# Layer 0 feed-forward schedule: slot windows of the seven-product units, and which of them read operand sums prepared in DRAM

A Trainium2 kernel in Tile, reviewed for correctness before it was run.

## The reference

~~~python
import jax
import jax.numpy as jnp
from jax import lax
import numpy as np
D_MODEL = 2048
BATCH = 1
SEQ = 256
DEPTH = 2
GRID_W = 64
POOL_WINDOWS = (2, 4, 8, 16)
POOL_GROUPS = 4
POOL_GROUP_W = D_MODEL // 16
POOL_W = POOL_GROUPS * POOL_GROUP_W
ATT_HEAD_DIM = 128
ATT_HEADS = (D_MODEL - POOL_W) // ATT_HEAD_DIM
ATT_KV_HEADS = 4
ATT_GROUP = ATT_HEADS // ATT_KV_HEADS
Q_W = ATT_HEADS * ATT_HEAD_DIM
KV_W = ATT_KV_HEADS * ATT_HEAD_DIM
Q_BLOCK = 128
ROPE_THETA = 10000.0
AB_IN_W = POOL_W + Q_W + 2 * KV_W
AB_OUT_W = POOL_W + Q_W
MLSTM_HEADS = 8
MLSTM_HEAD_DIM = D_MODEL // MLSTM_HEADS
MLSTM_W = MLSTM_HEADS * MLSTM_HEAD_DIM
MLSTM_CHUNK = 64
C_IN_W = 4 * MLSTM_W + 4 * MLSTM_HEADS
FORGET_BIAS = 3.0
D_FF = 5632
CONV_WIDTH = 3
NORM_EPS = 1e-6
kernel_name = "hybrid_pool_gqa_mlstm_convffn_encoder"
def rms_norm(x, g):
    xf = x.astype(jnp.float32)
    y = xf * lax.rsqrt(jnp.mean(xf * xf, axis=-1, keepdims=True) + NORM_EPS)
    return (y * g.astype(jnp.float32)).astype(x.dtype)
def axial_rope(seq_len):
    rows = seq_len // GRID_W
    row = jnp.repeat(jnp.arange(rows), GRID_W).astype(jnp.float32)
    col = jnp.tile(jnp.arange(GRID_W), rows).astype(jnp.float32)
    half = ATT_HEAD_DIM // 2
    inv = 1.0 / (ROPE_THETA ** (jnp.arange(0, half, 2, dtype=jnp.float32) / half))
    a_r = row[:, None] * inv[None, :]
    a_c = col[:, None] * inv[None, :]
    ang = jnp.concatenate([a_r, a_r, a_c, a_c], axis=-1)
    return jnp.cos(ang)[:, None, :], jnp.sin(ang)[:, None, :]
def apply_rope(x, cos, sin):
    xf = x.astype(jnp.float32)
    half = ATT_HEAD_DIM // 2
    quarter = ATT_HEAD_DIM // 4
    def rot(z):
        return jnp.concatenate([-z[..., quarter:], z[..., :quarter]], axis=-1)
    rotated = jnp.concatenate([rot(xf[..., :half]), rot(xf[..., half:])], axis=-1)
    return (xf * cos + rotated * sin).astype(x.dtype)
def multiscale_pool(u, pool_w, pool_scale):
    b, s, _ = u.shape
    uf = u.astype(jnp.float32).reshape(b, s, POOL_GROUPS, POOL_GROUP_W)
    cs = jnp.concatenate(
        [jnp.zeros((b, 1, POOL_GROUPS, POOL_GROUP_W), jnp.float32), jnp.cumsum(uf, axis=1)], axis=1
    )
    t = jnp.arange(s)
    means = []
    for gi, w in enumerate(POOL_WINDOWS):
        lo = jnp.clip(t - w // 2, 0, s)
        hi = jnp.clip(t + w // 2, 0, s)
        csg = cs[:, :, gi]
        window_sum = jnp.take(csg, hi, axis=1) - jnp.take(csg, lo, axis=1)
        means.append(window_sum / (hi - lo).astype(jnp.float32)[None, :, None])
    pooled = jnp.stack(means, axis=2) - uf
    y = jnp.einsum("bsgc,gcd->bsgd", pooled, pool_w.astype(jnp.float32))
    y = y.reshape(b, s, POOL_W) * pool_scale.astype(jnp.float32)
    return y.astype(u.dtype)
def blocked_gqa(q, k, v):
    b, s, _, _ = q.shape
    nb = s // Q_BLOCK
    scale = ATT_HEAD_DIM ** -0.5
    qb = q.reshape(b, nb, Q_BLOCK, ATT_KV_HEADS, ATT_GROUP, ATT_HEAD_DIM).transpose(1, 0, 2, 3, 4, 5)
    def one_block(q_blk):
        scores = jnp.einsum("bqkgd,bskd->bkgqs", q_blk, k).astype(jnp.float32) * scale
        probs = jax.nn.softmax(scores, axis=-1).astype(v.dtype)
        return jnp.einsum("bkgqs,bskd->bqkgd", probs, v)
    out = lax.map(one_block, qb)
    return out.transpose(1, 0, 2, 3, 4, 5).reshape(b, s, Q_W)
def mlstm_one_direction(q, k, v, i_pre, f_pre):
    b, h, s, d = q.shape
    L = MLSTM_CHUNK
    nc = s // L
    def chunks(z):
        return jnp.moveaxis(z.reshape((b, h, nc, L) + z.shape[3:]), 2, 0)
    logf = jax.nn.log_sigmoid(f_pre)
    mask = jnp.tril(jnp.ones((L, L), dtype=bool))
    def step(carry, inp):
        c_st, n_st, m_st = carry
        qc, kc, vc, ic, lfc = inp
        bcum = jnp.cumsum(lfc, axis=-1)
        dmat = bcum[..., :, None] - bcum[..., None, :] + ic[..., None, :]
        dmat = jnp.where(mask, dmat, -jnp.inf)
        m_inter = bcum + m_st[..., None]
        m_t = jnp.maximum(m_inter, jnp.max(dmat, axis=-1))
        w = jnp.exp(dmat - m_t[..., None])
        a_inter = jnp.exp(m_inter - m_t)
        scores = jnp.einsum("bhtd,bhsd->bhts", qc, kc) * w
        num = jnp.einsum("bhts,bhse->bhte", scores, vc) + a_inter[..., None] * jnp.einsum(
            "bhtd,bhde->bhte", qc, c_st
        )
        den = jnp.sum(scores, axis=-1) + a_inter * jnp.einsum("bhtd,bhd->bht", qc, n_st)
        h_out = num / jnp.maximum(jnp.abs(den), jnp.exp(-m_t))[..., None]
        b_last = bcum[..., -1]
        g_s = b_last[..., None] - bcum + ic
        m_next = jnp.maximum(b_last + m_st, jnp.max(g_s, axis=-1))
        decay = jnp.exp(b_last + m_st - m_next)
        ws = jnp.exp(g_s - m_next[..., None])
        c_new = decay[..., None, None] * c_st + jnp.einsum("bhs,bhsd,bhse->bhde", ws, kc, vc)
        n_new = decay[..., None] * n_st + jnp.einsum("bhs,bhsd->bhd", ws, kc)
        return (c_new, n_new, m_next), h_out
    init = (
        jnp.zeros((b, h, d, d), jnp.float32),
        jnp.zeros((b, h, d), jnp.float32),
        jnp.zeros((b, h), jnp.float32),
    )
    _, hs = lax.scan(step, init, (chunks(q), chunks(k), chunks(v), chunks(i_pre), chunks(logf)))
    return jnp.moveaxis(hs, 0, 2).reshape(b, h, s, d)
def mlstm_mixer(h, w_in, b_gate, h_norm, w_out):
    b, s, _ = h.shape
    proj = h @ w_in
    def heads(z):
        return z.reshape(b, s, MLSTM_HEADS, MLSTM_HEAD_DIM).transpose(0, 2, 1, 3).astype(jnp.float32)
    q = heads(proj[..., :MLSTM_W]) * (MLSTM_HEAD_DIM ** -0.5)
    k = heads(proj[..., MLSTM_W:2 * MLSTM_W])
    v = heads(proj[..., 2 * MLSTM_W:3 * MLSTM_W])
    o_gate = jax.nn.sigmoid(proj[..., 3 * MLSTM_W:4 * MLSTM_W].astype(jnp.float32))
    gates = proj[..., 4 * MLSTM_W:].astype(jnp.float32) + b_gate.astype(jnp.float32)
    gates = gates.reshape(b, s, 4, MLSTM_HEADS).transpose(2, 0, 3, 1)
    h_fw = mlstm_one_direction(q, k, v, gates[0], gates[1])
    def flip(z):
        return jnp.flip(z, axis=2)
    h_bw = flip(mlstm_one_direction(flip(q), flip(k), flip(v), flip(gates[2]), flip(gates[3])))
    hsum = (h_fw + h_bw).transpose(0, 2, 1, 3)
    hn = hsum * lax.rsqrt(jnp.mean(hsum * hsum, axis=-1, keepdims=True) + NORM_EPS)
    hn = hn * h_norm.astype(jnp.float32).reshape(MLSTM_HEADS, MLSTM_HEAD_DIM)
    y = (hn.reshape(b, s, MLSTM_W) * o_gate).astype(h.dtype)
    return y @ w_out
def conv_ffn(x, w_up, conv_w, conv_b, w_down):
    u = x @ w_up
    up = jnp.pad(u, ((0, 0), (1, 1), (0, 0)))
    c = conv_w.astype(u.dtype)
    u = c[0] * up[:, :-2] + c[1] * up[:, 1:-1] + c[2] * up[:, 2:] + conv_b.astype(u.dtype)
    gate, val = jnp.split(u, 2, axis=-1)
    return (jax.nn.silu(gate) * val) @ w_down
def setup_inputs(seed: int = 0) -> dict:
    key = jax.random.key(seed)
    ks = jax.random.split(key, 20)
    n_even = (DEPTH + 1) // 2
    n_odd = DEPTH // 2
    f32 = jnp.float32
    def dense(k, shape, fan_in):
        return jax.random.normal(k, shape, f32) * (fan_in ** -0.5)
    def gain(k, shape):
        return 1.0 + 0.02 * jax.random.normal(k, shape, f32)
    x = jax.random.normal(ks[0], (BATCH, SEQ, D_MODEL), f32)
    norm_mix = gain(ks[1], (DEPTH, D_MODEL))
    norm_ffn = gain(ks[2], (DEPTH, D_MODEL))
    w_in_ab = dense(ks[3], (n_even, D_MODEL, AB_IN_W), D_MODEL)
    pool_w = dense(ks[4], (n_even, POOL_GROUPS, POOL_GROUP_W, POOL_GROUP_W), POOL_GROUP_W)
    pool_scale = gain(ks[5], (n_even, POOL_W))
    q_norm = gain(ks[6], (n_even, ATT_HEAD_DIM))
    k_norm = gain(ks[7], (n_even, ATT_HEAD_DIM))
    w_out_ab = dense(ks[8], (n_even, AB_OUT_W, D_MODEL), AB_OUT_W)
    w_in_c = dense(ks[9], (n_odd, D_MODEL, C_IN_W), D_MODEL)
    gate_base = jnp.array([0.0, FORGET_BIAS, 0.0, FORGET_BIAS], f32)[None, :, None]
    b_gate_c = (gate_base + 0.1 * jax.random.normal(ks[10], (n_odd, 4, MLSTM_HEADS), f32)).reshape(
        n_odd, 4 * MLSTM_HEADS
    )
    h_norm_c = gain(ks[11], (n_odd, MLSTM_W))
    w_out_c = dense(ks[12], (n_odd, MLSTM_W, D_MODEL), MLSTM_W)
    w_up = dense(ks[13], (DEPTH, D_MODEL, 2 * D_FF), D_MODEL)
    conv_w = dense(ks[14], (DEPTH, CONV_WIDTH, 2 * D_FF), CONV_WIDTH)
    conv_b = 0.02 * jax.random.normal(ks[15], (DEPTH, 2 * D_FF), f32)
    w_down = dense(ks[16], (DEPTH, D_FF, D_MODEL), D_FF)
    return {
        "x": x,
        "norm_mix": norm_mix,
        "norm_ffn": norm_ffn,
        "w_in_ab": w_in_ab,
        "pool_w": pool_w,
        "pool_scale": pool_scale,
        "q_norm": q_norm,
        "k_norm": k_norm,
        "w_out_ab": w_out_ab,
        "w_in_c": w_in_c,
        "b_gate_c": b_gate_c,
        "h_norm_c": h_norm_c,
        "w_out_c": w_out_c,
        "w_up": w_up,
        "conv_w": conv_w,
        "conv_b": conv_b,
        "w_down": w_down,
    }
def reference(x, norm_mix, norm_ffn, w_in_ab, pool_w, pool_scale, q_norm, k_norm, w_out_ab,
              w_in_c, b_gate_c, h_norm_c, w_out_c, w_up, conv_w, conv_b, w_down):
    b, s, _ = x.shape
    cos, sin = axial_rope(s)
    for layer in range(DEPTH):
        h = rms_norm(x, norm_mix[layer])
        if layer % 2 == 0:
            e = layer // 2
            proj = h @ w_in_ab[e]
            u = proj[..., :POOL_W]
            q = proj[..., POOL_W:POOL_W + Q_W].reshape(b, s, ATT_HEADS, ATT_HEAD_DIM)
            k = proj[..., POOL_W + Q_W:POOL_W + Q_W + KV_W].reshape(b, s, ATT_KV_HEADS, ATT_HEAD_DIM)
            v = proj[..., POOL_W + Q_W + KV_W:].reshape(b, s, ATT_KV_HEADS, ATT_HEAD_DIM)
            q = apply_rope(rms_norm(q, q_norm[e]), cos, sin)
            k = apply_rope(rms_norm(k, k_norm[e]), cos, sin)
            pool_out = multiscale_pool(u, pool_w[e], pool_scale[e])
            att_out = blocked_gqa(q, k, v)
            mixed = jnp.concatenate([pool_out, att_out], axis=-1) @ w_out_ab[e]
        else:
            o = layer // 2
            mixed = mlstm_mixer(h, w_in_c[o], b_gate_c[o], h_norm_c[o], w_out_c[o])
        x = x + mixed
        x = x + conv_ffn(rms_norm(x, norm_ffn[layer]), w_up[layer], conv_w[layer], conv_b[layer], w_down[layer])
    return x
_drawn_inputs = setup_inputs
def setup_inputs(seed=0):
    import zlib
    import numpy as np
    out = dict(_drawn_inputs(seed))
    spreads = {}
    factors = {'pool_scale': 4.151,
     'q_norm': 8.0,
     'k_norm': 8.0,
     'h_norm_c': 23.05,
     'norm_ffn': 3.138,
     'conv_b': 3.208}
    for name, (base, spread) in spreads.items():
        noise = np.random.default_rng([zlib.crc32(name.encode()), seed]).standard_normal(out[name].shape)
        drawn = base * np.exp(spread * noise) if base else spread * noise
        out[name] = jnp.asarray(drawn.astype(out[name].dtype))
    for name, factor in factors.items():
        out[name] = (out[name] * factor).astype(out[name].dtype)
    return out
~~~

## The kernel before

This version passed the check below.

Parts that the change does not touch are left out, as marked.

~~~python
from contextlib import ExitStack
import numpy as np
import concourse.bass as bass
import concourse.tile as tile
from concourse import mybir
from concourse._compat import with_exitstack
F32 = mybir.dt.float32
F32R = mybir.dt.float32r
AF = mybir.ActivationFunctionType
ALU = mybir.AluOpType
AX = mybir.AxisListType
PSUM = bass.MemoryType.PSUM
P = 128
D = 2048
S = 256
KT = D // P
GRID_W = 64
THETA = 10000.0
EPS = 1e-6
HD = 128
HEADS = 12
KVH = 4
GROUP = HEADS // KVH
WINDOWS = (2, 4, 8, 16)
MH = 8
MD = 256
DFF = 5632
FT = DFF // P
FCH = [4, 8, 8, 8, 8, 8]
CH = 8
NEG = -1.0e30
NGATE = 96 + 8
WARM = 5
ATT_PARTS = [[4 + h for h in range(8)], [0, 1, 2, 3], [4 + h for h in range(8, 12)]]
ML_PARTS = [list(range(12)), list(range(12, 16))]
NG = 4 * KT
NB = D // 512
C_ID = 0
C_ONE = C_ID + P
C_CONV = C_ONE + P
C_PSC = C_CONV + 2 * 88 * 4
C_HN = C_PSC + 4
NC_ALL = C_HN + 16
A_QN = 0
A_COS = A_QN + 512
A_PW = A_COS + 512
A_INV = A_PW + 512
NC_ATT = A_INV + 1024
M_MSK = 0
M_BG = M_MSK + 512
NC_ML = M_BG + 1
class Stream:
# ... lines 53 to 64 left out
    def load(self, pieces=1):
# ... lines 66 to 68 left out
        w = self.home(i, True).tile([P, CH * P], F32, tag="w", name=f"w{i}")
# ... lines 70 to 87 left out
    def made_tile(self, key):
        if key not in self.made:
            self.made[key] = self.dpool.tile([P, 2048], F32, tag=f"G{key}", name=f"G{key}")
        return self.made[key]
    def make_step(self, key, full, part, src):
        pin, sync, add = self.tc.keep_in_program_order, self.nc.sync, self.nc.gpsimd
        G = self.made_tile(key)
# ... lines 95 to 121 left out
    def split(self, then=None):
# ... lines 123 to 125 left out
        hl = self.home(i, False).tile([P, 2, CH * P], F32R, tag="hl", name=f"hl{i}")
# ... lines 127 to 181 left out
def trunk(ctx: ExitStack, tc: tile.TileContext, gx, xT, xn, call, catt, cml, weights, make, out):
    nc = tc.nc
    v, a, g, pe = nc.vector, nc.scalar, nc.gpsimd, nc.tensor
    def pool(name, bufs, **kw):
        return ctx.enter_context(tc.tile_pool(name=name, bufs=bufs, **kw))
# ... lines 187 to 196 left out
    cst = cp.tile([P, NC_ALL], F32, tag="call", name="cst")
    gcol = cp.tile([P, NG], F32, tag="gcol", name="gcol")
    a_x = actp.tile([P, KT, S], F32, tag="B1", name="xT")
    x = xp.tile([P, 2, D], F32, tag="x", name="x")
    made = pool("made", 1, space=bass.MemoryType.DRAM)
    st = Stream(tc, wp, sp, made, weights, make, 5, 2)
    gx0 = actp.tile([P, NG + 2 * S], F32, tag="B0", name="gx0")
# ... lines 204 to 222 left out
    def rsqrt(ss, n, scale, name):
        t = smp.tile([P, n], F32, tag=f"rv{n}", name=f"rv_{name}")
        v.tensor_scalar(t, ss, scale, EPS, ALU.mult, ALU.add)
        y = smp.tile([P, n], F32, tag=f"ry{n}", name=f"ry_{name}")
        g.tensor_tensor(y, t, mhalf[:, :n], ALU.pow)
        e = smp.tile([P, n], F32, tag=f"re{n}", name=f"re_{name}")
# ... lines 229 to 233 left out
    mhalf = cp.tile([P, 8], F32, tag="mhalf", name="mhalf")
# ... lines 235 to 237 left out
    wps = psp.tile([P, 512], F32, tag="ps", name="wps")
    wact = smp.tile([P, 8], F32, tag="qss", name="wact")
# ... lines 240 to 242 left out
    class Norm:
        def __init__(self, n):
            self.n = n
            self.xx = actp.tile([P, KT, 2, S], F32R, tag="A", name=f"xx{n}")
            self.ss = smp.tile([P, 2, NB], F32, tag="nss", name=f"nss{n}")
# ... lines 248 to 254 left out
        def block(self, b):
            for k in (4 * b, 4 * b + 2):
                tr = psp.tile([P, 2, S], F32, tag="ps", name=f"xt{self.n}_{k}")
# ... lines 258 to 275 left out
        def squares(self, b):
            for t in range(2):
                sq = sm1.tile([P, 512], F32, tag="sq", name=f"sq{self.n}_{b}{t}")
                a.activation(sq, x[:, t, b * 512 : b * 512 + 512], AF.Square, accum_out=self.ss[:, t, b : b + 1])
        def finish(self):
            n = self.n
            yield from wv.wait(lambda: self.blocks == NB)
            s2 = smp.tile([P, 2], F32, tag="nsum", name=f"nsum{n}")
# ... lines 284 to 286 left out
            if n % 2 == 0:
                rr = dram.tile([2, P], F32, tag="rr", name=f"rr{n}")
                g.dma_start(rr.rearrange("t p -> p t"), self.rcol)
                R = sm1.tile([P, S], F32, tag="R", name=f"R{n}")
# ... lines 291 to 293 left out
            dg = sm1.tile([P, 2 * P + 16], F32, tag="dg", name=f"dg{n}")[:, : 2 * P]
# ... lines 295 to 298 left out
            pr = psp.tile([P, 512], F32, tag="ps", name=f"npr{n}")
            mm(pr[:, 0:S], ones, dg.rearrange("p a b -> p (a b)"), True, True)
            R = sm1.tile([P, S], F32, tag="R", name=f"R{n}")
            v.tensor_copy(R, pr[:, 0:S])
            self.R = R
    def stat_group(act, kts, name):
        ps = mmp.tile([P, 2, 2, S], F32, tag="mm", name=name)
# ... lines 306 to 336 left out
    def mov_group(act, name, width=512, before=None, after=None):
        ps = mmp.tile([P, 2, 512 if width > 256 else width], F32, tag="mm", name=name)
# ... lines 339 to 356 left out
    def gather(tp, ps, name):
        tb = tp.tile([P, 2, S], F32, tag="tb", name=f"tb_{name}")
# ... lines 359 to 367 left out
    def out_proj(cat, norm, name, parts, ready):
        pss = [mmp.tile([P, 2, 512], F32, tag="mm", name=f"op{name}_{i}") for i in range(2)]
# ... lines 370 to 373 left out
        for b in range(NB):
            if b >= 2:
                ps = mmp.tile([P, 2, 512], F32, tag="mm", name=f"op{name}_{b}")
# ... lines 377 to 381 left out
    def attention_layer(norm, nxt):
        with ExitStack() as es:
            def lp(name, bufs):
                return es.enter_context(tc.tile_pool(name=name, bufs=bufs, reuse_waits="tile"))
# ... lines 386 to 389 left out
            tab = kp.tile([P, 4, 2, P], F32, tag="tab", name="tab")
            def block(ps, ti, dst, name):
                rot = tp.tile([P, 2, 512], F32, tag="rot", name=f"rot_{name}")
                ss = smp.tile([P, 8], F32, tag="qss", name=f"qss_{name}")
                sq = sm1.tile([P, 512], F32, tag="sq", name=f"hsq_{name}")[:, :P]
# ... lines 395 to 398 left out
                for t in range(2):
                    t2 = t1p.tile([P, 512], F32, tag=f"qt2{t}", name=f"qt2_{name}{t}")
# ... lines 401 to 430 left out
                for h2 in range(2):
                    if name != "k":
                        yield from wv.take("qt")
                    tr = psp.tile([P, 2, S], F32, tag="ps", name=f"tr_{name}{h2}")
# ... lines 435 to 447 left out
            def head(h, qt, hh, kt, vt, rq):
                yield from wv.take("pr")
                kv = h // GROUP
                sc = psp.tile([P, 2, S], F32, tag="ps", name=f"sc{h}")
# ... lines 452 to 457 left out
                mx = smp.tile([P, 2], F32, tag="mx", name=f"mx{h}")
# ... lines 459 to 461 left out
                pr = tp.tile([P, 2, S], F32, tag="pr", name=f"pr{h}")
                sm = smp.tile([P, 2], F32, tag="sm", name=f"sm{h}")
# ... lines 464 to 474 left out
                tr = psp.tile([P, 2, S], F32, tag="ps", name=f"ptr{h}")
# ... lines 476 to 478 left out
                pt = tp.tile([P, 2, 2, S], F32R, tag="pt", name=f"pt{h}")
# ... lines 480 to 484 left out
                ov = psp.tile([P, 2, S], F32, tag="ps", name=f"ov{h}")
# ... lines 486 to 524 left out
            kt = kp.tile([P, 2, 4, S], F32R, tag="kt", name="kt")
            vt = kp.tile([P, 2, 2, 512], F32R, tag="vt", name="vt")
            def k_block(ps):
                yield from block(ps, 2, lambda h2: kt[:, :, 2 * h2 : 2 * h2 + 2, :], "k")
            def q_block(ps, qb, gap):
                yield from wv.wait(lambda: qb == 0 or f"q{qb - 1}" in done)
                qt = []
                def dst(i):
                    qt.append(tp.tile([P, 2, 2, S], F32R, tag="qt", name=f"qt{qb}{i}"))
                    return qt[i]
                rq = yield from block(ps, 0, dst, f"q{qb}")
                rs = smp.tile([P, 8], F32, tag="rs", name=f"rs{qb}")
# ... lines 537 to 541 left out
            def pool_group(ps, g2):
                if g2 == 0:
                    pw = tp.tile([P, 4, P], F32, tag="rot", name="pw")
                    a.dma_start(pw.rearrange("p g d -> p (g d)"), catt[:, A_PW : A_PW + 512])
                    inv = tp.tile([P, 4, S], F32, tag="rot", name="inv")
# ... lines 547 to 552 left out
                pad = tp.tile([P, 2, S + 16], F32, tag="q0", name=f"pad{g2}")
                for j in range(2):
# ... lines 555 to 562 left out
                    while n < w:
                        nx = t1p.tile([P, S + 16], F32, tag=(f"w{j}", f"qt2{j}")[n.bit_length() % 2],
# ... lines 565 to 573 left out
                py = psp.tile([P, 2, S], F32, tag="ps", name=f"py{g2}")
# ... lines 575 to 583 left out
            kc = tp.tile([P, A_PW], F32, tag="rot", name="katt")
# ... lines 585 to 596 left out
            catb.extend(actp.tile([P, 8, 2, S], F32R, tag=f"B{i}", name=f"cat{i}") for i in range(2))
# ... lines 598 to 603 left out
            vf = tp.tile([P, 2, 512], F32, tag="rot", name="vf")
# ... lines 605 to 621 left out
    def mlstm_layer(norm, nxt):
        with ExitStack() as es:
            def lp(name, bufs):
                return es.enter_context(tc.tile_pool(name=name, bufs=bufs, reuse_waits="tile"))
            kp, tp, t1p = lp("ml_c", 1), lp("ml_t", 2), lp("ml_1", 1)
            kc = kp.tile([P, NC_ML], F32, tag="kc", name="kml")
            a.dma_start(kc, cml)
            catb = [actp.tile([P, 8, 2, S], F32R, tag=f"B{i}", name=f"mcat{i}") for i in range(2)]
# ... lines 630 to 633 left out
            gd = es.enter_context(tc.tile_pool(name="ml_d", bufs=1, space=bass.MemoryType.DRAM)).tile(
                [40, S], F32, tag="gd", name="gd")
            gate = []
            def gates(ps):
                gn = t1p.tile([P, 2, P], F32, tag="arg", name="gn")
# ... lines 639 to 644 left out
                tr = psp.tile([P, S], F32, tag="ps", name="gtr")[:NGATE]
                for t in range(2):
                    pe.transpose(tr[:, t * P : t * P + P], gn[:, t, :NGATE], ident)
                pre = kp.tile([NGATE, S], F32, tag="pre", name="pre")
                v.tensor_scalar_add(pre, tr, kc[:NGATE, M_BG : M_BG + 1])
                ra = t1p.tile([40, 4, S], F32, tag="og", name="rows_a")
                rb = t1p.tile([40, 4, S], F32, tag="at", name="rows_b")
# ... lines 652 to 668 left out
                gr = kp.tile([40, S], F32, tag="gr", name="gr")
# ... lines 670 to 672 left out
                cols = psp.tile([P, 2, 2, 40], F32, tag="ps", name="cols")
# ... lines 674 to 678 left out
                mc = kp.tile([P, 2, 8, 2, 2], F32, tag="mc", name="mc")
# ... lines 680 to 684 left out
            def scaled(ps, name, scale):
                u = gather(tp, ps, name)
                v.scalar_tensor_tensor(u, u, scale, bc(norm.R, 2), ALU.mult, ALU.mult)
                r = tp.tile([P, 2, 2, S], F32R, tag=name[0] + "hl", name=f"hl_{name}")
# ... lines 689 to 697 left out
            def head(h, q, kk, vt, hh):
                yield from wv.wait(lambda: gate)
                gr, mc = gate
                G = t1p.tile([P, 2, S], F32, tag="G", name=f"G{h}")
# ... lines 702 to 704 left out
                arg = t1p.tile([P, 6 * P], F32, tag="arg", name=f"arg{h}")
# ... lines 706 to 710 left out
                qk = psp.tile([P, 2, S], F32, tag="ps", name=f"qk{h}")
# ... lines 712 to 717 left out
                den = smp.tile([P, 4], F32, tag="den", name=f"den{h}")
# ... lines 719 to 721 left out
                r = smp.tile([P, 4], F32, tag="denr", name=f"denr{h}")
# ... lines 723 to 725 left out
                A = t1p.tile([P, 2, S], F32, tag="Amat", name=f"A{h}")
# ... lines 727 to 732 left out
                tr = psp.tile([P, 2, S], F32, tag="ps", name=f"atr{h}")
# ... lines 734 to 736 left out
                at = t1p.tile([P, 2, 2, S], F32R, tag="at", name=f"at{h}")
# ... lines 738 to 740 left out
                av = psp.tile([P, 2, MD], F32, tag="ps", name=f"av{h}")
# ... lines 742 to 748 left out
                ss = smp.tile([P, 2], F32, tag="hss", name=f"hss{h}")
                hn = tp.tile([P, 2, MD], F32, tag="hn", name=f"hn{h}")
# ... lines 751 to 756 left out
            def gated(ps, heads):
                og = t1p.tile([P, 2, len(heads) * MD], F32, tag="og", name=f"og{heads[0]}")
# ... lines 759 to 761 left out
                for i, h in enumerate(heads):
# ... lines 763 to 771 left out
                    tr = psp.tile([P, 2, S], F32, tag="ps", name=f"htr{h}")
# ... lines 773 to 784 left out
            for hp in range(MH // 2):
                vf = t1p.tile([P, 2, 512], F32, tag="vf", name=f"mvf{hp}")
# ... lines 787 to 794 left out
                vt = t1p.tile([P, 2, 2, 512], F32R, tag="vt", name=f"mvt{hp}")
                a.copy(vt[:, 0], vf)
                v.tensor_sub(vt[:, 1], vf, vt[:, 0].bitcast(F32))
                if hp == 0:
                    nrcol = kp.tile([P, 2], F32, tag="nrcol", name="nrcol")
# ... lines 800 to 809 left out
    def ffn_layer(layer, norm, nxt):
        with ExitStack() as es:
            def lp(name, bufs):
                return es.enter_context(tc.tile_pool(name=name, bufs=bufs, reuse_waits="tile"))
# ... lines 814 to 820 left out
            def tail(u, f, gt, i):
                y = tp.tile([P, 2, S], F32, tag="y", name=f"y{layer}_{f}")
# ... lines 823 to 834 left out
            def up(f, gt, i):
                ps = mmp.tile([P, 2, 2, S], F32, tag="mm", name=f"up{layer}_{f}")
# ... lines 837 to 844 left out
            def sums():
                vv = actp.tile([P, 2, KT // 2, S], F32, tag="B1", name=f"v{layer}")
# ... lines 847 to 856 left out
                    v.tensor_add(s3, a11, a21)
                    yield 3.0
                    v.scalar_tensor_tensor(s2, s1, -1.0, a11, ALU.mult, ALU.subtract)
                    v.tensor_sub(s4, s3, a12)
                    v.tensor_sub(s4, s4, a22)
                    yield 4.0
                    for j in range(4):
                        hi, lo = (sx[:, j, 4 * h : 4 * h + 4, i, :] for i in range(2))
                        a.copy(hi, raw[:, j])
                        v.tensor_sub(lo, raw[:, j], hi.bitcast(F32))
                        yield 2.0
            def product(bank, act, w, c, first, last):
                (xh, xl), (wh, wl) = act, (w[:, j, c : c + 512] for j in range(2))
                mm(bank, xh, wh, first, False)
                mm(bank, xh, wl, False, False)
                mm(bank, xl, wh, False, last)
                wv.tick(0.68)
            def block_of(k, t):
                return [norm.xx[:, k, j, t * P : t * P + P] for j in range(2)]
            def sum_of(j, p):
                return [sx[:, j, p, i, :] for i in range(2)]
            def quads(fs, c, i0, name):
                def bank(j):
                    return psp.tile([P, 512], F32, tag="ps", name=f"p{j}_{name}")
                def part(j):
                    return cp1.tile([P, 512], F32, tag=f"c{j}", name=f"c{j}_{name}")
                m = KT // 2
                r0, r1 = norm.rcol[:, 0:1], norm.rcol[:, 1:2]
                for p in range(m):
                    ends = p == 0, p == m - 1
                    if p == 0:
                        wv.until(lambda: not late)
                        late.update((0, 2))
                    hl = st.next()
                    if p == 0:
                        b1, b5 = bank(1), bank(5)
                    product(b1, block_of(2 * p, 0), hl, 0, *ends)
                    product(b5, sum_of(0, p), hl, 512, *ends)
                    yield
                    hl = st.next()
                    if p == 0:
                        b6, b4 = bank(6), bank(4)
                    product(b6, sum_of(1, p), hl, 0, *ends)
                    product(b4, block_of(2 * p + 1, 1), hl, 512, *ends)
                    if p == m - 1:
                        c12, c21, c22 = part(12), part(21), part(22)
                        a.activation(c12, b1, AF.Copy, scale=n0)
                        a.activation(c21, b1, AF.Copy, scale=r1)
                        a.activation(c22, b5, AF.Copy, scale=r1)
                        v.scalar_tensor_tensor(c12, b6, n0, c12, ALU.mult, ALU.add)
                    yield
                for p in range(m):
                    hl = st.next()
                    product(b5, sum_of(3, p), hl, 512, False, p == m - 1)
                    product(b6, sum_of(2, p), hl, 0, False, p == m - 1)
                    if p == m - 1:
                        v.scalar_tensor_tensor(c21, b6, r1, c21, ALU.mult, ALU.add)
                        v.tensor_add(c22, c22, c21)
                        v.scalar_tensor_tensor(c21, b4, r1, c21, ALU.mult, ALU.subtract)
                        v.scalar_tensor_tensor(c12, b5, n0, c12, ALU.mult, ALU.add)
                    yield
                    if p % 2:
                        hl = st.next()
                        for n in range(2):
                            product(b1, block_of(2 * (p - 1 + n) + 1, 0), hl, n * 512, False, p - 1 + n == m - 1)
                        if p == m - 1:
                            c11 = part(11)
                            a.activation(c11, b1, AF.Copy, scale=r0)
                            gt = g_of(c)
                            wv.add(finish(c12, c22, fs[2:], gt, i0 + 2, name), 3.0)
                            wv.add(finish(c11, c21, fs[:2], gt, i0, name), 11.0)
                        yield
            def finish(top, bottom, fs, gt, i0, name):
                for n, f in enumerate(fs):
                    tr = psp.tile([P, 2, S], F32, tag="ps", name=f"tr{layer}_{f}")
                    for j in range(2):
                        for t, src in enumerate((top, bottom)):
                            c = (2 * j + n) * P
                            pe.transpose(tr[:, j, t * P : t * P + P], src[:, c : c + P], ident)
                    u = tp.tile([P, 2, S], F32, tag="tb", name=f"tb_{layer}_{f}")
                    a.copy(u, tr)
                    tail(u, f, gt, i0 + n)
                    yield 4.0
                late.discard(i0 % 4)
            def down_end(gt, b, kts):
                parts = [(0, 0, 512), (1, 0, 512)]
                pss = [psp.tile([P, 512], F32, tag="ps", name=f"end{i}") for i in range(2)]
                n = len(kts)
                def terms(i, k, hl):
                    t, c0, c1 = parts[i]
                    ps = pss[i][:, : c1 - c0]
                    wh, wl = (hl[:, j, k % 2 * 512 + c0 : k % 2 * 512 + c1] for j in range(2))
                    xh, xl = (gt[:, k, j, t * P : t * P + P] for j in range(2))
                    mm(ps, xh, wh, k == kts[0], False)
                    mm(ps, xh, wl, False, False)
                    mm(ps, xl, wh, False, k == kts[-1])
                for k in kts[:-2]:
                    if k % 2 == 0:
                        hl = st.next()
                    for i in range(2):
                        terms(i, k, hl)
                hl = st.next()
                for i, (t, c0, c1) in enumerate(parts):
                    for k in kts[-2:]:
                        terms(i, k, hl)
                    xs = x[:, t, b * 512 + c0 : b * 512 + c1]
                    v.tensor_add(xs, xs, pss[i][:, : c1 - c0])
                    nc.sync.dma_start(out[:, t, b * 512 + c0 : b * 512 + c1], xs)
            def down(c, gt, b):
                kts = list(range(FCH[c]))
                last = c == len(FCH) - 1
                if last and nxt is None and b == NB - 1:
                    down_end(gt, b, kts)
                    return
                ps = mmp.tile([P, 2, 512], F32, tag="mm", name=f"dn{layer}_{c}_{b}")
                for k in range(0, len(kts), 2):
                    mov_part(ps, lambda k: gt[:, k], kts[k : k + 2], k == 0, k == len(kts) - 2)
                    if k < len(kts) - 2:
                        yield
                residual(ps, b)
                if last and nxt is None:
                    nc.sync.dma_start(out[:, :, b * 512 : b * 512 + 512], x[:, :, b * 512 : b * 512 + 512])
                elif last:
                    nxt.add(b)
                yield
            wv.add(norm.finish(), 4.0)
            sx = xsp.tile([P, 4, KT // 2, 2, P], F32R, tag="sx", name=f"sx{layer}")
            n0 = xsp.tile([P, 64], F32, tag="n0", name=f"n0_{layer}")[:, 0:1]
            def sums_ready():
                yield from wv.wait(lambda: norm.R is not None)
                v.tensor_scalar_mul(n0, norm.rcol[:, 0:1], -1.0)
                yield from sums()
            wv.add(sums_ready(), 14.0)
            st.la, st.sa, st.more = 7, 3, (lp(f"fw{layer}", 1), lp(f"fh{layer}", 1), st.at + len(_ffn_plan(layer)))
            gts, run, late = {}, {}, set()
            def g_of(c):
                if c not in gts:
                    gts[c] = actp.tile([P, 8, 2, S], F32R, tag=f"B{c % 2}", name=f"g{layer}_{c}")
                return gts[c]
            for step in _ffn_plan(layer):
                kind, c = step[:2]
                key = step[:3]
                if key not in run:
                    f0 = sum(FCH[:c])
                    run[key] = (up(f0 + step[2], g_of(c), step[2]) if kind == "n" else
                                down(c, gts[c], step[2]) if kind == "d" else
                                quads([f0 + 4 * step[2] + j for j in range(4)], c, 4 * step[2], f"{layer}_{c}{step[2]}"))
                next(run[key], None)
            for e in run.values():
                assert next(e, None) is None
            st.la, st.sa, st.more = 5, 2, None
    norms = [Norm(0), None]
    norms[1] = Norm(1)
    attention_layer(norms[0], norms[1])
    norms.append(Norm(2))
    ffn_layer(0, norms[1], norms[2])
    norms.append(Norm(3))
    mlstm_layer(norms[2], norms[3])
    ffn_layer(1, norms[3], None)
def _stat(w, kts):
    k = len(kts)
    t = w.reshape(k, P, 2, P)[:, :, :, :]
    return t.reshape(k // 4, 4, P, 2, P).transpose(0, 2, 1, 3, 4).reshape(k // 4, P, CH * P)
def _mov(w):
    return w.reshape(-1, 2, P, 512).transpose(0, 2, 1, 3).reshape(-1, P, CH * P)
def _out_chunks(w, parts):
    t = w.reshape(KT, P, D)
    def some(kts, c):
        return _mov(t[kts][:, :, c : c + 512].reshape(len(kts) * P, 512))
    out = [some(kts, c) for kts in parts for c in (0, 512)]
    return np.concatenate(out + [some(sum(parts, []), c) for c in range(1024, D, 512)])
def _att_chunks(w_in, w_out):
    pool_w, q_w = 512, HEADS * HD
    cols = [pool_w + q_w, pool_w, pool_w + q_w + 512, pool_w + 512, pool_w + 1024]
    a = [_mov(w_in[:, c : c + 512]) for c in cols]
    a += [_stat(w_in[:, c : c + 256], range(KT)) for c in (0, 256)]
    return np.concatenate(a), _out_chunks(w_out, ATT_PARTS)
def _ml_chunks(w_in, w_out):
    a = []
    for hp in range(MH // 2):
        c = 2 * D + hp * 512
        a.append(_mov(w_in[:, c : c + 512]) if hp else _stat(w_in[:, c + MD : c + 512], range(KT)))
        for h in (2 * hp, 2 * hp + 1):
            for part in (0, 1):
                c = part * D + h * MD
                a.append(_stat(w_in[:, c : c + 256], range(KT)))
        wo = w_in[:, 3 * D + hp * 512 : 3 * D + hp * 512 + 512]
        a.append(_mov(wo))
    return np.concatenate(a), _out_chunks(w_out, ML_PARTS)
def _up_chunks(w):
    t = w.reshape(KT // 4, 4, P, 2, FT, P)
    return np.ascontiguousarray(t.transpose(4, 0, 2, 1, 3, 5)).reshape(FT * (KT // 4), P, CH * P)
def _down_chunks(w):
    out, k0 = [], 0
    for n in FCH:
        rows = w[k0 * P : (k0 + n) * P]
        out += [_mov(rows[:, c : c + 512]) for c in range(0, D, 512)]
        k0 += n
    return np.concatenate(out)
UNITS = (
    ((1, 1, 17, 39, 2), (2, 1, 46, 64, 2), (3, 1, 71, 99, 0), (4, 1, 106, 128, 2), (5, 1, 135, 157, 2)),
    ((1, 1, 17, 39, 2), (2, 1, 46, 67, 2), (3, 1, 74, 97, 2), (4, 1, 104, 128, 2), (5, 1, 135, 157, 2)),
)
def _ffn_plan(layer):
    slots = []
    for c, n in enumerate(FCH):
        fill = [("n", c, i) for i in range(n) if not any(u[0] == c and u[1] == i // 4 for u in UNITS[layer])]
        if c:
            per = len(fill) // NB
            fill = sum(([*fill[per * b : per * b + per], ("d", c - 1, b)] for b in range(NB)), [])
            if c == 2 and any(u[:2] == (1, 1) for u in UNITS[layer]):
                fill = [fill[i] for i in (0, 2, 1, 4, 3, 6, 5, 7)]
        for e in fill:
            slots += [e] * (4 if e[0] == "n" else FCH[e[1]] // 2)
    here = [[] for _ in slots]
    m = KT // 2
    for c, h, lo, hi, _ in UNITS[layer]:
        one, two = 2 * m, m + m // 2
        step = (hi - lo - 3) / (one + two)
        for k in range(one + two):
            here[int(lo + k * step + (3 if k >= one else 0))].append(("s", c, h))
    plan = []
    for e, extra in zip(slots, here):
        plan += [e] + extra
    for b in range(NB):
        plan += [("d", len(FCH) - 1, b)] * (FCH[-1] // 2)
    return plan
def _quad_chunks(w, units):
    four, last = [], []
    for c, h, *_ in units:
        f = sum(FCH[:c]) + 4 * h
        t = w.reshape(KT // 2, 2, P, 2, FT, P)[:, :, :, :, f : f + 4]
        t = t.reshape(KT // 2, 2, P, 2, 2, 2, P).transpose(0, 1, 4, 2, 3, 5, 6).reshape(KT // 2, 2, 2, P, 512)
        b11, b12, b21, b22 = (t[:, k, n] for k in range(2) for n in range(2))
        four.append(np.concatenate([b11, b12, b22, b21], axis=2))
        last.append(np.concatenate([b21[0::2], b21[1::2]], axis=2))
    return [np.ascontiguousarray(np.stack(e)) for e in (four, last)]
def _ffn_order(layer, up, dn, four, last):
    pos, seq = {}, []
    m = KT // 2
    d0 = [sum(FCH[:c]) // 2 * NB for c in range(len(FCH))]
    for step in _ffn_plan(layer):
        kind, c, i = step
        n = pos.get(step, 0)
        pos[step] = n + 1
        if kind == "n":
            seq.append(up[(sum(FCH[:c]) + i) * 4 + n])
        elif kind == "d":
            seq.append(dn[d0[c] + i * (FCH[c] // 2) + n])
        else:
            u = [e[:2] for e in UNITS[layer]].index((c, i))
            made = UNITS[layer][u][4]
            if n >= 2 * m and (n - 2 * m) % 3 == 2:
                seq.append(last[u, (n - 2 * m) // 3])
                continue
            at = n // 2 if n < 2 * m else (n - 2 * m) // 3 * 2 + (n - 2 * m) % 3
            q, key = four[u, at], f"{layer}{c}{i}_{at}"
            if n >= 2 * m:
                seq.append(("made", ((key, 1, 2), q[:, 1024:1536])) if made == 1 else ("left", q[:, 512:1536]))
            elif n % 2:
                seq.append(("made", ((key, 2, 4),)) if made else ("chain", q[:, 1024:2048]))
            else:
                seq.append(("made", (q[:, 0:512], (key, 0, 1))) if made else ("sum", q[:, 0:1024]))
    return seq
def _pairs(layer, four):
    return [(f"{layer}{c}{h}_{p}", made == 1, four[u, p]) for u, (c, h, _, _, made) in enumerate(UNITS[layer]) if made
            for p in range(KT // 2)]
def _make_steps(make, pairs, places):
    for (key, full, q), (at, gap) in zip(pairs, places):
        for part in range(4):
            make.setdefault(at + part * gap, []).append((key, full, part, q))
def _constants():
    rows = S // GRID_W
    row = np.repeat(np.arange(rows), GRID_W).astype(np.float32)
    col = np.tile(np.arange(GRID_W), rows).astype(np.float32)
    half = HD // 2
    inv = (1.0 / (np.float32(THETA) ** (np.arange(0, half, 2, dtype=np.float32) / np.float32(half)))).astype(np.float32)
    ar, ac = row[:, None] * inv[None, :], col[:, None] * inv[None, :]
    ang = np.concatenate([ar, ar, ac, ac], axis=-1).astype(np.float32)
    cos, sin = np.cos(ang), np.sin(ang)
    sign = np.tile(np.repeat(np.array([-1.0, 1.0], np.float32), 32), 2)
    sin = sin * sign[None, :]
    cs = np.stack([cos.reshape(2, P, HD), sin.reshape(2, P, HD)])
    cs = cs.transpose(2, 0, 1, 3).reshape(P, 512).astype(np.float32)
    t = np.arange(S)
    cnt = np.stack([np.clip(t + w // 2, 0, S) - np.clip(t - w // 2, 0, S) for w in WINDOWS])
    invc = np.broadcast_to((np.float32(1.0) / cnt.astype(np.float32)).reshape(1, -1), (P, 4 * S))
    i = np.arange(P)
    low = np.where(i[None, :] <= i[:, None], 0.0, NEG).astype(np.float32)
    up = np.where(i[None, :] >= i[:, None], 0.0, NEG).astype(np.float32)
    z = np.zeros((P, P), np.float32)
    masks = np.concatenate([z, low, up, z], axis=1)
    return cs, invc, masks
def kernel(**inputs):
    import concourse.bacc as _bacc
    from concourse.bass_utils import run_bass_kernel_spmd as _run
    f32 = np.float32
    i = {k: np.ascontiguousarray(val) for k, val in inputs.items()}
    cs, invc, masks = _constants()
    def per_part(vec):
        return vec.reshape(-1, P).T
    gains = np.concatenate(
        [per_part(i[n][l]) for l in range(2) for n in ("norm_mix", "norm_ffn")], axis=1)
    conv = []
    for l in range(2):
        parts = [per_part(i["conv_w"][l, j]) for j in range(3)] + [per_part(i["conv_b"][l])]
        conv.append(np.stack(parts, axis=2).reshape(P, 88 * 4))
    call = np.concatenate(
        [np.eye(P, dtype=f32), np.ones((P, P), f32)] + conv
        + [per_part(i["pool_scale"][0]), per_part(i["h_norm_c"][0])], axis=1)
    assert call.shape[1] == NC_ALL
    def rolled(vec):
        return vec.reshape(2, 2, 32)[:, ::-1].reshape(HD)
    def rep(vec):
        return np.broadcast_to(vec.reshape(1, -1), (P, vec.size))
    qn, kn = i["q_norm"][0], i["k_norm"][0]
    catt = np.concatenate(
        [rep(qn), rep(rolled(qn)), rep(kn), rep(rolled(kn)), cs,
         i["pool_w"][0].transpose(1, 0, 2).reshape(P, 512), invc], axis=1)
    assert catt.shape[1] == NC_ATT
    bgate = np.zeros((2, 2, 32), f32)
    bgate[:, :, :MH] = i["b_gate_c"][0].reshape(2, 2, MH).transpose(1, 0, 2)
    cml = np.concatenate([masks, bgate.reshape(P, 1)], axis=1)
    wgate = i["w_in_c"][0][:, 4 * D :].reshape(KT, P, 2, 2, MH).transpose(1, 0, 3, 2, 4).reshape(P, KT, 32)
    wv0 = i["w_in_c"][0][:, 2 * D : 2 * D + MD].reshape(KT, P, MD).transpose(1, 0, 2)
    m_g = np.concatenate([wv0, wgate], axis=2).reshape(P, KT * (MD + 32))
    a_in, a_out = _att_chunks(i["w_in_ab"][0], i["w_out_ab"][0])
    m_in, m_out = _ml_chunks(i["w_in_c"][0], i["w_out_c"][0])
    xT = i["x"][0].T.reshape(KT, P, S).transpose(1, 0, 2)
    arrays = {
        "gx": np.concatenate([gains, xT[:, 0:2].reshape(P, 2 * S)], axis=1), "xT": xT[:, 2:],
        "xn": i["x"][0].reshape(2, P, D).transpose(1, 0, 2),
        "call": call, "catt": catt, "cml": cml, "m_g": m_g,
        "a_in": a_in, "a_out": a_out, "m_in": m_in, "m_out": m_out,
    }
    for l in range(2):
        arrays[f"up{l}"] = _up_chunks(i["w_up"][l])
        arrays[f"dn{l}"] = _down_chunks(i["w_down"][l])
        arrays[f"q{l}"], arrays[f"b{l}"] = _quad_chunks(i["w_up"][l], UNITS[l])
    arrays = {k: np.ascontiguousarray(val) for k, val in arrays.items()}
    nc = _bacc.Bacc("TRN2", target_bir_lowering=False, num_devices=1)
    t = {k: nc.dram_tensor(f"in_{k}", val.shape, F32, kind="ExternalInput").ap() for k, val in arrays.items()}
    o = nc.dram_tensor("out", (P, 2, D), F32, kind="ExternalOutput").ap()
    def chunks(name):
        return [t[name][j] for j in range(arrays[name].shape[0])]
    def ffn(l):
        return _ffn_order(l, chunks(f"up{l}"), chunks(f"dn{l}"), t[f"q{l}"], t[f"b{l}"])
    n = 3 * (MD + 32)
    vg = [t["m_g"][:, c : min(c + n, m_g.shape[1])] for c in range(0, m_g.shape[1], n)]
    pairs = [_pairs(l, t[f"q{l}"]) for l in range(2)]
    att, ml = chunks("a_in") + chunks("a_out"), vg + chunks("m_in") + chunks("m_out")
    weights = att + ffn(0)
    places = [[(24 + 13 * k // 2, 3) for k in range(10)] + [(90 + 31 * k // 3, 5) for k in range(22)]]
    at = len(weights) + len(ml)
    places.append([(at - 236 + 14 * k, 7) for k in range(6)] + [(at - 152 + 9 * k, 4) for k in range(17)]
                  + [(at + 5 + 12 * k, 6) for k in range(17)])
    make = {}
    for l in range(2):
        _make_steps(make, pairs[l], places[l])
    weights = weights + ml + ffn(1)
    with tile.TileContext(nc, schedule_with_timeline_sim=True) as tc:
        trunk(tc, t["gx"], t["xT"], t["xn"], t["call"], t["catt"], t["cml"], weights, make, o)
    r = _run(nc, [{f"in_{k}": val for k, val in arrays.items()}], core_ids=[0])
    y = r.results[0]["out"]
    return np.ascontiguousarray(y.transpose(1, 0, 2)).reshape(1, S, D)
~~~

## The change

Each layer's feed-forward up-projection runs some groups of four feature tiles as seven-product block units, interleaved with ordinary up and down steps. The edit re-times layer 0. Unit 3 now takes its weight sums ready-made from DRAM and fits in the shorter window 71 to 90, while unit 4 forms its sums on the fly over the longer window 97 to 128. Unit 5 starts one slot later, and the number of prepared units stays at four, so the background preparation schedule is kept.

~~~diff
--- before.py
+++ after.py
@@ -1053,9 +1053,9 @@
         out += [_mov(rows[:, c : c + 512]) for c in range(0, D, 512)]
         k0 += n
     return np.concatenate(out)
 UNITS = (
-    ((1, 1, 17, 39, 2), (2, 1, 46, 64, 2), (3, 1, 71, 99, 0), (4, 1, 106, 128, 2), (5, 1, 135, 157, 2)),
+    ((1, 1, 17, 39, 2), (2, 1, 46, 64, 2), (3, 1, 71, 90, 2), (4, 1, 97, 128, 0), (5, 1, 136, 157, 2)),
     ((1, 1, 17, 39, 2), (2, 1, 46, 67, 2), (3, 1, 74, 97, 2), (4, 1, 104, 128, 2), (5, 1, 135, 157, 2)),
 )
 def _ffn_plan(layer):
     slots = []
~~~

## The check

The check is the build for the chip, then a run in the instruction-level simulator with its race detector on. The run must end, and the outputs must be finite and agree with the reference within bounds. The ways it can end:

A. it passes
B. a data race: two accesses to the same memory (SBUF, PSUM or DRAM) that nothing orders, a PSUM bank conflict among them
C. a semaphore race: a wait that different increments can meet, or an increment or clear that is not ordered with a wait and can change what the wait sees
D. deadlock or hang: instructions wait on each other for ever, whether the build finds the cycle, the simulator stops, or the run times out
E. NaN or inf turns up in an output or on the way
F. wrong values: finite, but they differ from the reference by more than the check allows
G. a read of memory that was never written or still holds another tile's data, or an access out of bounds
H. the build refuses the kernel: no space, an operand or instruction that the hardware rules do not allow, or a check of the builder such as low-precision accumulation
I. the chip stops the program with an error

## The review, before the run

The edit changes only `UNITS[0]`. That table drives `_ffn_plan` (order), `_ffn_order` (how each chunk is fetched) and `_pairs` (which sums `make_step` writes to the DRAM tiles `G{key}`). The list `places`, which says when each sum is made, is untouched.

**Safe: counts.** Four units are still made, so `_pairs` yields 32 entries against 10 + 22 places. Each unit still issues 28 steps. The slot total stays 168, and every unit's indices fall inside it.

**Safe: activation tiles.** `g_of(4)` reuses B0 from c=2. The last `("d", 2, 3)` is at slots 100–103 and the first `("n", 4, 0)` at 104. Unit 4 starts at 97 but asks for `g_of(c)` only at its end. Unit 3 ends near slot 89 and `("d", 3, 0)` comes at 108, which is more slack than before.

**Safe: PSUM and partial sums.** `wv.until(lambda: not late)` still separates one unit's `finish` from the next unit's banks and `c11`..`c22` tiles. The gap from unit 3 to unit 4 is about 8 slots, similar to the other gaps.

**Safe: unit 4 without prepared sums.** Its step is (128-97-3)/28 = 1.0, against 25/28 for the old unmade unit. "sum" and "chain" chunks therefore lie about as far apart as before. Numerics are the same algorithm.

**Doubtful: made before loaded.** The attention section holds 48 + 32 = 80 chunks, so ffn(0) starts at stream index 80. Units 1 and 2 put 56 extra steps ahead of unit 3, so its step k has stream index 137 + s_k + k. Here s_k = int(71 + 16k/28) for k < 16.

Pair p is fetched at k = 2p, as columns `(key, 0, 1)`, and at k = 2p+1, as `(key, 2, 4)`. Unit 3's pairs are now entries 16..23 of `_pairs`. They get `(90 + 31 * k // 3, 5)` with k = 6..13, and the four parts run at at, at+5, at+10 and at+15.

| p | fetched at | parts made at |
|---|---|---|
| 0 | 208, 209 | 152 … 167 |
| 4 | 220, 222 | 193, 198, 203, 208 |
| 5 | 223, 225 | 203, 208, 213, 218 |
| 6 | 226, 228 | 214, 219, 224, 229 |
| 7 | 230, 231 | 224, 229, 234, 239 |

Pair 6's last part comes one index after its final fetch. Pair 7 still has two parts to make when both its fetches are past. Loads also run ahead of use: `st.la, st.sa, st.more = 7, 3, ...`. If make steps follow the consuming index, pair 5 is marginal too and pair 7 may be fetched before any part is made.

In the old table these same places served unit 4, first fetched at index 271 with p=7 at 294. Everything was then made by 239. Unit 2's tightest pair is made by 156 and fetched at 176. Unit 5 is made by 322 and used from about 330. Only unit 3 breaks.

**What that does.** Tile's dependency tracking follows program order. A load placed before the store that fills those columns gets no read-after-write edge; the later store merely waits for the load. Each `G{key}` has its own tag in a DRAM pool with `bufs=1`, so no earlier contents mask the problem. The load reads bytes never written, which the simulator fills with NaN. The result is an unwritten read, or the NaN it brings if only that is reported.

No race is expected, because the write-after-read is tracked. No wait cycle appears, because the order is consistent. `Stream.load` and the code that runs `make` are not shown. To pass, make steps would have to run well ahead of their stated index, and nothing visible suggests that.

Least trust: unit 3's pairs 6 and 7 against the unchanged `places`.

Chances: A 6%, B 3%, C 1%, D 4%, E 26%, F 4%, G 48%, H 7%, I 1%.

Forecast: G

## The result

The version gave wrong values.

~~~text
output 0 (1, 256, 2048): relative error 5.252e-01 (under 2e-2 is asked for); farthest at (0, 221, 401): 54.9963493347168 for 8.848281860351562
~~~

## Why

The edit changes one table. In `UNITS[0]`, unit 3 becomes a prepared unit (last field 2), starting at slot 71. Unit 4 stops being one. The timetable for preparing the sums, `places`, stays as it was.

`_pairs` lists eight pairs for each unit whose last field is not zero, in unit order, and `_make_steps` zips that list with `places`. Entries 16 to 23 used to be unit 4's pairs and are now unit 3's. Their places are `90 + 31 * k // 3` with k = 6 to 13 and a gap of 5. Under the old table the sums were complete by index 239, and unit 4 fetched from 271 on.

Unit 3 fetches much earlier. The attention section holds 80 chunks, two earlier units add 56 steps, and the slots up to and including s_k add s_k + 1. Step k therefore stands at stream index 137 + s_k + k, with s_k = int(71 + 16k/28).

- Pair 6 is fetched at 226 and 228. Its parts are placed at 214, 219, 224 and 229, so the last comes too late.
- Pair 7 is fetched at 230 and 231. Its parts are placed at 224, 229, 234 and 239, so two come too late.

Each sum is built in four parts (`for part in range(4):`) inside one DRAM tile `G{key}`. `make_step` opens with `pin, sync, add = self.tc.keep_in_program_order, self.nc.sync, self.nc.gpsimd`. The Trainium skill's page "DMA: Bandwidth & Descriptors" ties accumulation during a DMA to GpSimd. The likely scheme is a copy followed by accumulating DMAs, whose body is left out. A fetch between parts then reads finite, half-built sums of weight blocks.

Such a fetch comes earlier in code order than the missing parts, so Tile makes those parts wait for it. Nothing is unordered and no wait closes a cycle, so the race detector stays silent. On this reading the products of unit 3 use wrong weights for these pairs. That affects four feature tiles, gate and value, of layer 0, and everything downstream. The check reports a relative error of 5.252e-01.

No repair is shown. Restoring the old `UNITS[0]` gives back the version that passed. To keep the new windows, the layer 0 places must move earlier. For example, `90 + 7 * k` for the second list puts pair 7's parts at 181 to 196, before 230 even with a load lookahead of 7. None of unit 2's or unit 5's places moves later, so they stay ahead of use. This is not run. It would cure the order, not silence the check. Unit 4's change to sums formed on the fly and unit 5's later start show no fault in the printed lines; neither was run alone.

The evidence does not settle whether `make` is keyed to the load index or to the consuming index. By load index, pairs 6 and 7 are partly built. By consuming index, with loads up to 7 ahead, pair 5 could also be caught and pair 7 might be read before its first part. The finite result favours the first, if unwritten DRAM reads as NaN here. Which columns each part fills, and the size of the error, cannot be derived from the printed lines.

## On a chip

Yes: if the fetch precedes the last parts of the sum in program order, the chip would also multiply by half-built weights and return wrong numbers with no error. This rests on the code and its index arithmetic; no chip run is shown.

## The review in hindsight

The review found the cause and the place, unit 3's pairs 6 and 7 against the unchanged `places`, but chose G and gave F only 4%.

The step that went wrong is "The load reads bytes never written, which the simulator fills with NaN." It assumed that no part had reached the columns when they were fetched. Its own table, which does not say which columns a part fills, gives reason to doubt this when both columns are read as stream positions: pair 6 has three parts placed before 226, and pair 7 has 224 and 229 before 230.

The remark that "no earlier contents mask the problem" looked only for an earlier tile. It passed over the earlier parts of the same sum. The printed signature `make_step(self, key, full, part, src)` and the names `sync, add` pointed to a sum built up in place, which holds a finite partial value between parts. Following that would have moved most of the weight from G and E to F. Whether making follows the load or the consuming index was rightly left open.

## What to carry to other kernels

When a schedule table moves a consumer, recompute every producer position that is paired with it by list order, and compare the last producing step with the first fetch, less any lookahead. A dependency tracker that follows program order need not object when a read stands before the write that was meant to feed it. Where a buffer is filled in several parts, ask what it holds between them: a sum built up in place can be finite and ordered when half built, and then shows up as wrong values rather than as NaN or a race.
